# A change to a kernel

A Trainium2 kernel in raw Bass. Each change is traced through the code before it is run; then its result is given, and at the end why.

## The inputs

From the reference program:

~~~python
D_MODEL = 1024
BATCH = 1
SEQ = 1024
DEPTH = 1
HEAD_DIM = 64
D_MIX = D_MODEL
N_HEADS_A = 8
N_HEADS_B = 8
WIDTH_A = N_HEADS_A * HEAD_DIM
WIDTH_B = N_HEADS_B * HEAD_DIM
ROT_DIM = HEAD_DIM // 4
ROPE_THETA = 500000.0
DILATED_PATTERNS = ((128, 1), (512, 4), (2048, 16))
WIN_BLOCK = 128
KV_LATENT = 128
IDX_HEADS = 4
IDX_DIM = 64
TOPK_MAX = 256
Q_BLOCK = 128
EPS = 1e-6
IN_SPLITS = (WIDTH_A, WIDTH_A, WIDTH_A, WIDTH_A,
             WIDTH_B, KV_LATENT, WIDTH_B,
             IDX_HEADS * IDX_DIM, IDX_DIM, IDX_HEADS)
D_IN = sum(IN_SPLITS)
kernel_name = "hybrid_dilated_window_dsa_parallel_heads"
_drawn_inputs = setup_inputs
def setup_inputs(seed: int = 0) -> dict:
    key = jax.random.key(seed)
    ks = jax.random.split(key, 12)
    x = jax.random.normal(ks[0], (BATCH, SEQ, D_MODEL), jnp.float32)
    start = jax.random.randint(ks[1], (BATCH, 1), 0, 4096, dtype=jnp.int32)
    positions = (start + jnp.arange(SEQ, dtype=jnp.int32)[None, :]).astype(jnp.int32)
    def gain(k, n):
        return 1.0 + 0.01 * jax.random.normal(k, (DEPTH, n), jnp.float32)
    return {
        "x": x,
        "positions": positions,
        "norm_in_gain": gain(ks[2], D_MODEL),
        "w_in": jax.random.normal(ks[3], (DEPTH, D_MODEL, D_IN), jnp.float32) * D_MODEL ** -0.5,
        "kv_norm_gain": gain(ks[4], KV_LATENT),
        "w_uk": jax.random.normal(ks[5], (DEPTH, KV_LATENT, HEAD_DIM), jnp.float32) * KV_LATENT ** -0.5,
        "w_uv": jax.random.normal(ks[6], (DEPTH, N_HEADS_B, KV_LATENT, HEAD_DIM), jnp.float32) * KV_LATENT ** -0.5,
        "idx_k_norm_gain": gain(ks[7], IDX_DIM),
        "branch_norm_gain_a": gain(ks[8], WIDTH_A),
        "branch_norm_gain_b": gain(ks[9], WIDTH_B),
        "w_out": jax.random.normal(ks[10], (DEPTH, D_MIX, D_MODEL), jnp.float32) * D_MIX ** -0.5,
        "final_norm_gain": 1.0 + 0.01 * jax.random.normal(ks[11], (D_MODEL,), jnp.float32),
    }
def setup_inputs(seed=0):
    import zlib
    import numpy as np
    out = dict(_drawn_inputs(seed))
    spreads = {}
    factors = {'kv_norm_gain': 19.118,
     'branch_norm_gain_a': 64.0,
     'branch_norm_gain_b': 64.0,
     'final_norm_gain': 31.992}
    for name, (base, spread) in spreads.items():
        noise = np.random.default_rng([zlib.crc32(name.encode()), seed]).standard_normal(out[name].shape)
        drawn = base * np.exp(spread * noise) if base else spread * noise
        out[name] = __import__('jax').numpy.asarray(drawn.astype(out[name].dtype))
    for name, factor in factors.items():
        out[name] = (out[name] * factor).astype(out[name].dtype)
    return out
~~~

## The kernel

This version passes the check below. Parts that the changes do not touch are left out, as marked.

~~~python
import math
import numpy as np
import concourse.bass as bass
from concourse import mybir
from contextlib import ExitStack
F32 = mybir.dt.float32
F32R = mybir.dt.float32r
BF16 = mybir.dt.bfloat16
I32 = mybir.dt.int32
U8 = mybir.dt.uint8
ALU = mybir.AluOpType
ACT = mybir.ActivationFunctionType
P = 128
SEQ = 1024
D = 1024
HD = 64
HA = HB = 8
WIDTH = HA * HD
# ... lines 19 to 22 left out
EPS = 1e-6
# ... lines 24 to 30 left out
T = SEQ // P
KT = D // P
# ... lines 33 to 35 left out
IDXW = IH * HD + HD + IH + LAT
CH_IDX, CH_QA, CH_KA, CH_VA, CH_QB, CH_ZA, CH_ZB, CH_OUT0, CH_OUT1 = range(9)
NIN = 7
CHUNK_COL = {CH_QA: QA0, CH_KA: KA0, CH_VA: VA0, CH_QB: QB0, CH_ZA: ZA0, CH_ZB: ZB0}
CHUNK_W = [IDXW] + [512] * 8
CI_IQ, CI_IK, CI_IW, CI_CKV = 0, IH * HD, IH * HD + HD, IH * HD + HD + IH
NSTAGE = 3
SPILL = 4
SEL = range(TOPK // P, T)
NSEL = len(SEL)
SOFF = {}
# ... lines 47 to 53 left out
HEADS = HA + HB
UNITS = [(head, t) for head in range(HEADS) for t in TORD]
NU = len(UNITS)
LAG_T, LAG_V = 3, 4
SM_SLOTS, PT_SLOTS = 4, 3
# ... lines 59 to 61 left out
def side_uses(i):
    if i >= NU:
        return []
    head, j = divmod(i, T)
    names = []
    if head == 0 and j < 2:
        names.append(("kbt", j))
    if head + 1 < HEADS and 2 <= j < 2 + len(prep_names(head + 1)):
# ... lines 70 to 75 stand in the diff
    for _h in range(IH):
        _at = (CH_QA * 4 + 1) * KT + 6 + (IH * _i + _h) // 3
        _names = IDX_STEPS.setdefault((_at // (4 * KT), _at // KT % 4, _at % KT), [])
# ... lines 79 to 83 left out
def transpose_uses():
    uses = [(("rows",), "V")]
# ... lines 86 to 90 left out
    uses += [(n, "V") for n in prep_names(0)]
    for i in range(NU + LAG_T):
        uses += [(n, "A" if n[0] == "vb" else "V") for n in side_uses(i)]
# ... lines 94 to 107 stand in the diff
        banks.append(bank)
        before.append(last.get(bank))
        last[bank] = n
    return banks, before
USE_BANK, USE_BEFORE = bank_ring()
def freed(n):
    return sum(e == "A" for _, e in USES[:n + 1]), sum(e == "V" for _, e in USES[:n + 1])
def rounded(n):
    return sum(e == "V" and name[0] not in ("p", "rows") for name, e in USES[:n + 1])
def hybrid_layer(nc, x, positions, norm_in_gain, w_in, kv_norm_gain, w_uk, w_uv, idx_k_norm_gain,
# ... lines 118 to 121 left out
    K = 1024
    def at(name, shape, dt, offset):
        size = int(np.prod(shape[1:])) * mybir.dt.size(dt)
        assert base + offset + size <= limit, (name, base + offset + size, limit)
        return nc.alloc_sbuf_tensor_at(name, shape, dt, offset=base + offset)
    cursor = [0]
    def sb(name, shape, dt=F32):
        o = cursor[0]
        cursor[0] += (int(np.prod(shape[1:])) * mybir.dt.size(dt) + 31) // 32 * 32
        return at(name, shape, dt, o)
    def sem(name):
        return ctx.enter_context(nc.semaphore(name))
    with ctx:
# ... lines 135 to 144 left out
        ms = sb("ms", [P, T])
        rs = sb("rs", [P, T])
        ms_i = sb("ms_i", [P, 2 * T])
# ... lines 148 to 154 stand in the diff
        denom = sb("denom", [P, HEADS, T])
        rden = sb("rden", [P, HEADS, T])
        cnt = sb("cnt", [P, NSEL])
# ... lines 158 to 160 left out
        acc = sb("acc", [P, NSEL], I32)
        mag = sb("mag", [P, NSEL], I32)
        cand = sb("cand", [P, NSEL], I32)
# ... lines 164 to 169 stand in the diff
        whi = at("whi", [P, KT, 512], F32R, o)
        wlo = at("wlo", [P, KT, 512], F32R, o + 16 * K)
        wraw = at("wraw", [P, NSTAGE, 512], F32, o + 32 * K)
        R = o + (32 + 2 * NSTAGE) * K
        uhi = at("uhi", [P, KT, SEQ], F32R, R)
        ulo = at("ulo", [P, KT, SEQ], F32R, R + 32 * K)
# ... lines 176 to 182 left out
        kb = at("kb", [P, T, 2, HD], F32, R + 60 * K)
        Q = R + 64 * K
        xraw = at("xraw", [P, T, D], F32, Q)
# ... lines 186 to 192 stand in the diff
        xsq = at("xsq", [P, 2, D], BF16, S + 17 * K)
        dist = at("dist", [P, SEQ], I32, S)
        resid = at("resid", [P, SEQ], I32, S + 4 * K)
# ... lines 196 to 210 stand in the diff
        posf = at("posf", [T, P], F32, W + 512)
        ang = at("ang", [P, T, HALF], F32, W + K)
        ang2 = at("ang2", [P, T, HALF], F32, W + K + 256)
        turns = at("turns", [P, T, HALF], F32, W + K + 512)
        turni = at("turni", [P, T, HALF], I32, W + K + 768)
# ... lines 216 to 234 stand in the diff
        s_rows = sem("gain_and_positions_in")
        s_small = sem("small_in")
        s_wf = [sem(f"w_first{k}_in") for k in range(KT)]
        s_w = [sem(f"w_in{n}") for n in range(NSTAGE)]
        s_wg = sem("w_times_gain")
        s_whi = sem("w_rounded")
        s_wsplit = sem("w_split")
# ... lines 242 to 246 left out
        s_tr = sem("transposed")
        s_hi = sem("rounded_part")
        s_fa = sem("freed_by_act")
        s_fv = sem("freed_by_dve")
        s_proj = sem("projected")
# ... lines 252 to 272 left out
        s_sc = sem("scores")
        s_mk = sem("masked")
        s_ex = sem("exps")
# ... lines 276 to 289 stand in the diff
        s_hr = sem("h_rstd")
        s_res = sem("result")
        s_out = sem("stored")
        block = ctx.enter_context(nc.Block())
        def w_landing(n):
            c, k = divmod(n, KT)
            if c == 0:
                return wfirst[k // (KT // 2)][:, k % (KT // 2), 0:IDXW], s_wf[k], 32
            m = n - KT
            return wraw[:, m % NSTAGE, :], s_w[m % NSTAGE], 16 * (m // NSTAGE + 1)
        def tbank(name, lanes=slice(0, P)):
            return psum[lanes, USE_BANK[USE_AT[name]], :]
        def mask_of(head, t):
            n = (t + 1) * P
            if head < HA:
                return strip[:, SEQ - n:SEQ]
# ... lines 306 to 311 stand in the diff
        def _(sp):
            def load_w(g):
                c, k = divmod(g, KT)
                if g >= KT + NSTAGE:
                    sp.wait_ge(s_wsplit, g - NSTAGE + 1)
                dst, sw, _ = w_landing(g)
                rows = slice(k * P, (k + 1) * P)
                if c == CH_IDX:
                    sp.dma_start(dst[:, 0:CI_CKV], w_in[0, rows, IQ0:D_IN]).then_inc(sw, 16)
                    sp.dma_start(dst[:, CI_CKV:IDXW], w_in[0, rows, CKV0:CKV0 + LAT]).then_inc(sw, 16)
                elif c < NIN:
                    sp.dma_start(dst, w_in[0, rows, CHUNK_COL[c]:CHUNK_COL[c] + 512]).then_inc(sw, 16)
# ... lines 324 to 329 stand in the diff
            sp.wait_ge(s_x[T - 3], 16)
            sp.dma_start(g_kv[:, :], kv_norm_gain.to_broadcast([P, LAT])).then_inc(s_small, 16)
            sp.dma_start(g_ik[:, :], idx_k_norm_gain.to_broadcast([P, HD])).then_inc(s_small, 16)
            sp.dma_start(uk[:, :], w_uk[0]).then_inc(s_small, 16)
            sp.dma_start(uv[:, :, :], w_uv[0].rearrange("h c d -> c h d")).then_inc(s_small, 16)
            def store_spill(c, t):
                n = (c - CH_QB) * T + t
                if c == CH_QB:
                    sp.wait_ge(s_rope, 2 * T + t + 1)
                    dst = q_dram
                else:
                    sp.wait_ge(s_pev, c * T + t + 1)
                    dst = z_dram[c - CH_ZA]
                sp.dma_start(dst[t], spill[:, n % SPILL, :]).then_inc(s_spill[n % SPILL], 16)
# ... lines 344 to 350 left out
                for t in range(6, T if c >= CH_QB else 0):
                    store_spill(c, t)
            for n in range(SPILL):
# ... lines 354 to 385 stand in the diff
            inv = np.float32(THETA) ** (-np.arange(0, ROT, 2, dtype=np.float32) / np.float32(ROT))
            g.memset(ident[:, :], 0.0).then_inc(s_const, 1)
            g.memset(neg_half[:, :], -0.5).then_inc(s_const, 1)
# ... lines 389 to 399 left out
                            base=TOPK - P, pattern=[[-1, TOPK]], channel_multiplier=1).then_inc(s_const, 1)
            g.iota(dist[:, :], pattern=[[-1, SEQ]], base=(T - 1) * P, channel_multiplier=1).then_inc(s_const, 1)
# ... lines 402 to 409 stand in the diff
            def rstd(dst, src):
                return g.tensor_tensor(dst, src, neg_half[:, 0:src.shape[1]], ALU.pow)
            steps = [0]
            def rope(v, t, heads, done):
# ... lines 414 to 416 left out
                g.tensor_tensor(ropeA[:, 0:heads, :], v[:, :, 0:ROT], c, ALU.mult).then_inc(s_ropei, 1)
                g.tensor_tensor(ropeB[:, 0:heads, :], v[:, :, 0:ROT], s, ALU.mult).then_inc(s_ropei, 1)
                pool.wait_ge(s_ropei, steps[0] + 2)
                g.tensor_tensor(v[:, :, 0:HALF], ropeA[:, 0:heads, 0:HALF], ropeB[:, 0:heads, HALF:ROT],
                                ALU.subtract).then_inc(s_ropei, 1)
                g.tensor_tensor(v[:, :, HALF:ROT], ropeA[:, 0:heads, HALF:ROT], ropeB[:, 0:heads, 0:HALF],
                                ALU.add).then_inc(done[0], 1)
# ... lines 424 to 469 left out
            pool.wait_ge(s_fa, freed(USE_AT[("kb",)])[0])
            for t in range(T):
                rope(kb[:, t, :, :], t, 2, roped_kb)
                if t < 2:
# ... lines 474 to 486 stand in the diff
            def w_high(n):
# ... lines 488 to 505 stand in the diff
            def bank_copy(name, dst):
                act.wait_ge(s_tr, USE_AT[name] + 1)
                a.activation(dst, tbank(name)[:, 0:dst.free_size()], ACT.Copy).then_inc(s_fa, 1)
            def squares(t):
# ... lines 510 to 520 left out
            act.wait_ge(s_fv, freed(USE_AT[("rows",)])[1])
# ... lines 522 to 583 left out
            def side(name):
                kind, head = name[0], name[1]
                if kind == "vb":
                    bank_copy(name, vb[:, head, :])
                    return
# ... lines 589 to 598 stand in the diff
            for name in prep_names(0):
                side(name)
            for i in range(NU + LAG_T):
                for name in side_uses(i):
                    side(name)
                if i >= LAG_T:
                    u = i - LAG_T
                    for n, (b, nb) in enumerate(PT_PARTS[u]):
                        if USES[USE_AT[("p", u, n)]][1] == "A":
                            if u >= PT_SLOTS:
                                act.wait_ge(s_pv, u - PT_SLOTS + 1)
                            bank_copy(("p", u, n), pt[:, u % PT_SLOTS, b * P:(b + nb) * P])
                if i < NU:
                    head, t = UNITS[i]
                    act.wait_ge(s_mk, i + 1)
# ... lines 614 to 640 stand in the diff
            te = nc.tensor
            def bank_free(name):
                before = USE_BEFORE[USE_AT[name]]
                if before is not None:
# ... lines 645 to 647 left out
                    if by_dve:
                        pe.wait_ge(s_fv, by_dve)
            def turn(name, tiles):
                bank_free(name)
                b = tbank(name)
                for j, v in enumerate(tiles):
                    ins = te.matmul(b[0:v.shape[1], j * P:(j + 1) * P], v, ident[:, :], start=True, stop=True,
                                    is_transpose=True)
                ins.then_inc(s_tr, 1)
            def both(v):
                return v.rearrange("p a d -> p (a d)")
            def x_turn(t):
                pe.wait_ge(s_x[t], 16)
                for gg in range(2):
# ... lines 662 to 671 stand in the diff
                        pe.wait_ge(s_wsplit, c * KT + k + 1)
                    for t in (2 * p, 2 * p + 1):
                        dst, cols = proj_bank(c, t), slice(t * P, (t + 1) * P)
                        if k == 0:
                            src_ready(t)
                        te.matmul(dst, uhi[:, k, cols], whi[:, k, 0:w], start=(k == 0), stop=False)
                        te.matmul(dst, uhi[:, k, cols], wlo[:, k, 0:w], start=False, stop=False)
                        ins = te.matmul(dst, ulo[:, k, cols], whi[:, k, 0:w], start=False, stop=(k == KT - 1))
                        if k == KT - 1:
                            ins.then_inc(s_proj, 1)
                        elif p == 3 and t == T - 1:
                            ins.then_inc(s_wused, 1)
                    if c == 0 and (p, k) in X_STEPS:
                        x_turn(X_STEPS[p, k])
                    for name in IDX_STEPS.get((c, p, k), ()):
                        idx_step(name)
            def idx_step(name):
# ... lines 689 to 697 left out
                else:
# ... lines 699 to 701 left out
                    if k0 == 0 and h == 0:
                        pe.wait_ge(s_fv, freed(USE_AT[("iq", t)])[1])
                    if n >= 2:
                        pe.wait_ge(s_rel, n - 1)
                    dst, q = psum[:, 2 + n % 2, 0:w], iqst[:, t % 2, h * P:(h + 1) * P]
                    te.matmul(dst, q, ikhi[:, k0:k0 + w], start=True, stop=False)
# ... lines 708 to 714 stand in the diff
            x_turn(0)
            x_turn(1)
            for c in range(NIN):
                for p in range(4):
                    pair(c, p, lambda t: pe.wait_ge(s_fv, freed(USE_AT[("x", t, 1)])[1]) if c == 0 else None)
            def side(name):
                kind, head = name[0], name[1]
                if kind == "vb":
# ... lines 723 to 728 stand in the diff
                else:
                    if head == HA and kind == "q":
# ... lines 731 to 736 left out
                    cols = slice(head % HA * HD, (head % HA + 1) * HD)
                    turn(name, [src[:, 4 * name[2] + j, cols] for j in range(4)])
            def scores(i):
# ... lines 740 to 743 left out
                if i % T == 0:
                    pe.wait_ge(s_fv, freed(USE_AT[prep_names(head)[-1]])[1])
# ... lines 746 to 748 left out
                for k0 in range(0, n, 512):
                    w = min(512, n - k0)
                    dst = psum[:, 2 + 2 * (i % 2) + k0 // 512, 0:w]
# ... lines 752 to 760 left out
            def values(u):
# ... lines 762 to 768 left out
                cols = slice(head % HA * HD, (head % HA + 1) * HD)
                dst = psum[:, OBANK[head % 2], t * HD:(t + 1) * HD]
                for b in range(t + 1):
                    ins = te.matmul(dst, pt[:, u % PT_SLOTS, b * P:(b + 1) * P], v[:, b, cols],
                                    start=(b == 0), stop=(b == t))
                ins.then_inc(s_pv, 1)
            pe.wait_ge(s_pev, NIN * T)
            pe.wait_ge(s_rel, IH * len(IDX_GROUPS))
            bank_free(("kb",))
            for t in range(T):
                ins = te.matmul(tbank(("kb",))[:, t * HD:(t + 1) * HD], ckvT[:, t * P:(t + 1) * P], uk[:, :],
                                start=True, stop=True)
            ins.then_inc(s_tr, 1)
# ... lines 782 to 784 left out
            for i in range(NU + LAG_V):
                for name in side_uses(i):
                    side(name)
                if i < NU:
                    scores(i)
                if LAG_T <= i < NU + LAG_T:
# ... lines 791 to 811 stand in the diff
            n_steps = [0]
            def step(ins):
                n_steps[0] += 1
                ins.then_inc(s_v, 1)
                dve.wait_ge(s_v, n_steps[0])
# ... lines 817 to 835 stand in the diff
                dve.wait_ge(s_const, 3 + HALF)
                step(v.tensor_tensor(ang[:, :, :], post[:, :].unsqueeze(2).to_broadcast([P, T, HALF]),
                                     freq[:, :].unsqueeze(1).to_broadcast([P, T, HALF]), ALU.mult))
# ... lines 839 to 864 left out
            def strip_end():
                step(v.scalar_tensor_tensor(mult[:, :], dist[:, :], 0.0, mult[:, :], ALU.is_ge, ALU.mult))
                step(v.tensor_scalar(strip[:, :], mult[:, :], 0.0, -BIG, ALU.is_equal, ALU.mult))
                for m in range(2, len(PATTERNS) + 1):
# ... lines 869 to 883 stand in the diff
                    strip_pattern(p)
            for n, (t0, t1) in enumerate(IDX_TILES):
# ... lines 886 to 888 left out
                for t in range(t0, t1):
                    dve.wait_ge(s_pev, t + 1)
                    for j, (c0, c1) in enumerate(((CI_CKV, IDXW), (CI_IK, CI_IW))):
                        col = proji[:, t, c0:c1]
                        step(v.tensor_tensor_reduce(out=junk[:, 0:c1 - c0], in0=col, in1=col, scale=1.0,
                                                    scalar=0.0, op0=ALU.mult, op1=ALU.add,
                                                    accum_out=ms_i[:, j * T + t:j * T + t + 1]))
# ... lines 896 to 898 left out
                v.tensor_scalar(m, m, 1.0 / HD, EPS, ALU.mult, ALU.add).then_inc(s_mi, 1)
# ... lines 900 to 963 left out
            def tie_step(n):
                j, part = divmod(n, 5)
                w, s = (SEL[j] + 1) * P, score[:, rows(SEL[j])]
                if n == 0:
                    dve.wait_ge(s_wsplit, (NIN + 1) * KT)
# ... lines 969 to 972 left out
                elif part == 2:
                    step(v.scalar_tensor_tensor(eq[:, 0:w], rank[:, 0:w], need[:, j:j + 1], eq[:, 0:w],
                                                ALU.is_le, ALU.mult))
                elif part == 3:
# ... lines 977 to 982 stand in the diff
                    return
# ... lines 984 to 989 stand in the diff
                    q = qst[:, head % 2, cols]
                    part_low(name, q[HD:P], q[0:HD], slice(0, HD))
                else:
                    part_low(name, klo[:, head % 2, cols], khi[:, head % 2, cols])
            def mask(i):
# ... lines 995 to 997 left out
                if i >= SM_SLOTS:
                    dve.wait_ge(s_tr, USE_AT[("p", i - SM_SLOTS, len(PT_PARTS[i - SM_SLOTS]) - 1)] + 1)
                b = 2 + 2 * (i % 2)
                src = psum[:, b:b + 2, :].rearrange("p a b -> p (a b)")[:, 0:n]
                v.tensor_tensor_reduce(out=sm[:, i % SM_SLOTS, 0:n], in0=src, in1=mask_of(head, t), scale=-SCALE,
                                       scalar=3e38, op0=ALU.add, op1=ALU.min,
                                       accum_out=shift[:, i:i + 1]).then_inc(s_mk, 1)
            def normalise(head):
                dve.wait_ge(s_pv, T * (head + 1))
                dve.wait_ge(s_ex, T * (head + 1))
                v.reciprocal(rden[:, head, :], denom[:, head, :]).then_inc(s_rd, 1)
                dve.wait_ge(s_rd, head + 1)
                dst = (qa if head < HA else qb)[:, :, head % HA * HD:(head % HA + 1) * HD]
# ... lines 1011 to 1016 stand in the diff
                for name in side_uses(i):
                    side(name)
# ... lines 1019 to 1022 left out
                if i >= LAG_T:
                    u = i - LAG_T
                    for n, (b, nb) in enumerate(PT_PARTS[u]):
                        name = ("p", u, n)
                        if USES[USE_AT[name]][1] == "V":
                            dve.wait_ge(s_tr, USE_AT[name] + 1)
                            if u >= PT_SLOTS:
                                dve.wait_ge(s_pv, u - PT_SLOTS + 1)
                            v.tensor_copy(pt[:, u % PT_SLOTS, b * P:(b + nb) * P], tbank(name)[:, 0:nb * P])\
                                .then_inc(s_fv, 1)
# ... lines 1033 to 1094 stand in the diff
    import numpy as _np
    import concourse.bacc as _bacc
    from concourse import mybir as _mybir
# ... lines 1098 to 1100 left out
    for name in _INS:
        a = _np.ascontiguousarray(inputs[name])
        arrays[f"in_{name}"] = a
        args.append(nc.dram_tensor(f"in_{name}", a.shape, _mybir.dt.from_np(a.dtype), kind="ExternalInput").ap())
    args.append(nc.dram_tensor("out", (1, SEQ, D), F32, kind="ExternalOutput").ap())
# ... lines 1106 to 1108 left out
~~~

## The check

Each version is built for the chip and then run in the instruction-level simulator with its race detector on. The run must end, and the outputs must be finite and agree with the reference within bounds. A version can fail by a data race, a semaphore race, a deadlock, NaN or inf, wrong values, a read of memory that it has not written, or a refusal by the build. The simulator fills memory that was never written with NaN and refuses most reads of bytes that still belong to an earlier tile.

## Change 1, to the kernel above

~~~diff
--- before.py
+++ after.py
@@ -70,6 +70,8 @@
         names.append(prep_names(head + 1)[j - 2])
     if head < HA and j == 6:
         names.append(("vb", head))
+    if head >= HA and j == 6:
+        names.append(("ya", head - HA))
     return names
 IDX_STEPS = {(CH_QA, 1, 3): [("ckv", 0), ("ik", 0), ("ckv", 1), ("ik", 1), ("iq", SEL[0])]}
 for _i, (_t, _k0, _w) in enumerate(IDX_GROUPS):
@@ -94,14 +96,13 @@
         if i >= LAG_T:
             u = i - LAG_T
             uses += [(("p", u, n), "A" if part == (0, 4) else "V") for n, part in enumerate(PT_PARTS[u])]
-    for t in range(T):
-        uses += [(("y", t, g), "V") for g in range(2)]
+    uses += [(("yb", t), "V") for t in range(T)]
     return uses
 USES = transpose_uses()
 USE_AT = {name: n for n, (name, _) in enumerate(USES)}
 def bank_ring():
     banks, before, last = [], [], {}
-    first, end = USE_AT[("kb",)], USE_AT[("y", 0, 0)]
+    first, end = USE_AT[("kb",)], USE_AT[("yb", 0)]
     for n in range(len(USES)):
         ring = (1, 6, 5) if first <= n < end else (1, 6)
         bank = ring[(n - first) % len(ring)]
@@ -148,7 +149,7 @@
         rs_i = sb("rs_i", [P, 2 * T])
         ms_y = sb("ms_y", [P, 2 * T])
         rs_y = sb("rs_y", [P, 2 * T])
-        ms_o = sb("ms_o", [P, T])
+        ms_o = sb("ms_o", [P, 2 * T])
         rs_o = sb("rs_o", [P, T])
         iw = sb("iw", [P, T, IH])
         shift = sb("shift", [P, NU])
@@ -164,6 +165,7 @@
         bit = sb("bit", [P, 2], I32)
         need = sb("need", [P, NSEL])
         ginT = sb("ginT", [P, KT])
+        gyT = sb("gyT", [P, KT])
         ropeA = sb("ropeA", [P, HA, ROT])
         ropeB = sb("ropeB", [P, HA, ROT])
         o = (cursor[0] + 63) // 64 * 64
@@ -186,7 +188,6 @@
         qa = at("qa", [P, T, WIDTH], F32, Q)
         ka = at("ka", [P, T, WIDTH], F32, Q + 16 * K)
         qb = at("qb", [P, T, WIDTH], F32, Q + 16 * K)
-        sq = at("sq", [P, 2, D], F32, Q)
         S = Q + 32 * K
         score = at("score", [P, STOT], F32, S)
         ckvT = at("ckvT", [P, SEQ], F32, S + 17 * K)
@@ -196,15 +197,14 @@
         ikdup = at("ikdup", [P, T, 2, HD], F32, S)
         hit = at("hit", [P, SEQ], F32, S + 8 * K)
         mult = at("mult", [P, SEQ], F32, S + 12 * K)
-        hres = at("hres", [P, T, D], F32, S)
+        hres = [at("hres0", [P, T, 512], F32, S), at("hres1", [P, T, 512], F32, Q)]
+        fgain = at("fgain", [P, D], F32, S + 17 * K)
         V = S + 21 * K
         proji = at("proji", [P, T, IDXW], F32, V)
         va = at("va", [P, T, WIDTH], F32, V)
         ikhi = at("ikhi", [P, SEQ], F32R, V + 16 * K)
         iklo = at("iklo", [P, SEQ], F32R, V + 20 * K)
         pt = at("pt", [P, PT_SLOTS, SEQ], F32, V + 16 * K)
-        fgain = at("fgain", [P, D], F32, V + 16 * K)
-        gy = at("gy", [P, D], F32, V + 20 * K)
         W = V + 24 * K
         iqst = at("iqst", [P, 2, IH * P], F32R, W)
         posr = at("posr", [T, P], I32, W)
@@ -216,19 +216,27 @@
         post = at("post", [P, T], F32, W + 2 * K)
         freq = at("freq", [P, HALF], F32, W + 2 * K + 64)
         junk = at("junk", [P, P], F32, W + 3 * K)
+        gyr = at("gyr", [KT, P], F32, W + 2 * K + 640)
         ginr = at("ginr", [KT, P], F32, W + 2 * K + 128)
         eq = at("eq", [P, SEQ], BF16, W + 4352 + 8 * K)
         rank = at("rank", [P, SEQ], F32, o + 32 * K)
         hits = at("hits", [P, STOT], U8, W)
         relu = at("relu", [P, 4, 512], F32, W + 4352)
         spill = at("spill", [P, SPILL, 512], F32, W + 4352)
-        zin = at("zin", [P, 2, 2, 512], F32, W + 4352)
+        za_in = at("za_in", [P, 2, 512], F32, W + 4352)
+        zb_in = at("zb_in", [P, 2, T, HD], F32, W + 4352 + 4 * K)
+        ysq = at("ysq", [P, 2, 512], BF16, W + 4352 + 8 * K)
+        yhi = [at("yhi_a", [P, KT // 2, SEQ], F32R, V), at("yhi_b", [P, KT // 2, SEQ], F32R, R + 32 * K)]
+        ylo = [at("ylo_a", [P, KT // 2, SEQ], F32R, R + 16 * K), at("ylo_b", [P, KT // 2, SEQ], F32R, R + 48 * K)]
+        whi1 = at("whi1", [P, KT, 512], F32R, R)
+        wlo1 = at("wlo1", [P, KT, 512], F32R, V + 16 * K)
         kdup = at("kdup", [P, 2, T, 2, HD], F32, W + 4352)
         wfirst = [at("wfirst0", [P, KT // 2, 512], F32, V + 16 * K),
                   at("wfirst1", [P, KT // 2, 512], F32, W + 4352)]
         psum = ctx.enter_context(nc.psum_tensor("psum", [P, 8, 512], F32))
         PROJ_BANKS = ((0, 7), (4, 5))
         OBANK = (0, 7)
+        OUT_BANKS = ((4, 5), (2, 3), (0, 7))
         q_dram = nc.dram_tensor("qb_spill", [T, P, WIDTH], F32, kind="Internal").ap()
         z_dram = [nc.dram_tensor(f"z{b}_spill", [T, P, WIDTH], F32, kind="Internal").ap() for b in range(2)]
         s_x = [sem(f"x_in{t}") for t in range(T)]
@@ -276,14 +284,16 @@
         s_pv = sem("pv")
         s_rd = sem("rden_done")
         s_on = sem("o_normed")
-        s_z = [sem(f"z_in{n}") for n in range(2)]
-        s_y = sem("gated")
+        s_za = [sem(f"za_in{n}") for n in range(2)]
+        s_zb = [sem(f"zb_in{n}") for n in range(2)]
+        s_ya = sem("a_gated")
+        s_yb = sem("b_gated")
         s_yss = sem("y_squares")
         s_ym = sem("y_means")
         s_yr = sem("y_rstd")
-        s_ys = sem("y_scaled")
-        s_xr = [sem(f"residual_in{n}") for n in range(4)]
-        s_gend = sem("end_gains_in")
+        s_xr = [[sem(f"residual{c}_in{n}") for n in range(T // 2)] for c in range(2)]
+        s_gend = sem("final_gain_in")
+        s_h0 = sem("branch_a_added")
         s_h = sem("residual_added")
         s_hs = sem("h_squares")
         s_hm = sem("h_means")
@@ -306,6 +316,8 @@
             if t in SOFF:
                 return score[:, SOFF[t]:SOFF[t] + n]
             return causal[:, TOPK - n:TOPK]
+        def w_split(c):
+            return (whi1, wlo1) if c == CH_OUT1 else (whi, wlo)
         def proj_bank(c, t):
             return psum[:, PROJ_BANKS[((c * T + t) // 2) % 2][t % 2], 0:CHUNK_W[c]]
         @block.sync
@@ -324,6 +336,9 @@
                 else:
                     sp.dma_start(dst, w_out[0, rows, (c - NIN) * 512:(c - NIN + 1) * 512]).then_inc(sw, 16)
             sp.dma_start(ginr[:, :], norm_in_gain.rearrange("o (t p) -> (o t) p", p=P)).then_inc(s_rows, 16)
+            for b, gain in enumerate((branch_norm_gain_a, branch_norm_gain_b)):
+                sp.dma_start(gyr[b * KT // 2:(b + 1) * KT // 2, :],
+                             gain.rearrange("o (t p) -> (o t) p", p=P)).then_inc(s_rows, 16)
             sp.dma_start(posr[:, :], positions.rearrange("o (t p) -> (o t) p", p=P)).then_inc(s_rows, 16)
             for k in range(KT):
                 load_w(k)
@@ -354,32 +369,40 @@
                 sp.wait_ge(s_spill[n], 16 * 3 * T // SPILL)
             sp.wait_ge(s_tr, USE_AT[("k", HA - 1, 1)] + 1)
             sp.dma_start(qb[:, :, :], q_dram.rearrange("t p n -> p t n")).then_inc(s_qb, 16)
-            def load_z(t):
+            def load_za(t):
                 if t >= 2:
-                    sp.wait_ge(s_yss, 2 * (t - 1))
-                for b in range(2):
-                    sp.dma_start(zin[:, t % 2, b, :], z_dram[b][t]).then_inc(s_z[t % 2], 16)
-            sp.wait_ge(s_tr, USE_AT[("k", HA - 1, 1)] + 1)
-            load_z(0)
-            load_z(1)
+                    sp.wait_ge(s_ya, t - 1)
+                sp.dma_start(za_in[:, t % 2, :], z_dram[0][t]).then_inc(s_za[t % 2], 16)
+            def load_zb(m):
+                if m >= 2:
+                    sp.wait_ge(s_yb, m - 1)
+                sp.dma_start(zb_in[:, m % 2, :, :], z_dram[1][:, :, m * HD:(m + 1) * HD]
+                             .rearrange("t p d -> p t d")).then_inc(s_zb[m % 2], 16)
+            for m in range(HB):
+                load_za(m)
+                load_zb(m)
+            for k in range(NSTAGE):
+                load_w(CH_OUT1 * KT + k)
+            xt = x[0].rearrange("(t p) n -> p t n", p=P)
+            def load_residual(c, n):
+                sp.dma_start(hres[c][:, 2 * n:2 * n + 2, :], xt[:, 2 * n:2 * n + 2, c * 512:(c + 1) * 512])\
+                    .then_inc(s_xr[c][n], 16)
+            sp.dma_start(fgain[:, :], final_norm_gain.unsqueeze(0).to_broadcast([P, D])).then_inc(s_gend, 16)
+            sp.wait_ge(s_tr, USE_AT[("ya", T - 1)] + 1)
+            sp.wait_ge(s_yss, T)
+            for n in range(T // 2):
+                load_residual(1, n)
             sp.wait_ge(s_mk, NU)
-            sp.wait_ge(s_pv, NU)
-            sp.dma_start(gy[:, 0:WIDTH], branch_norm_gain_a.to_broadcast([P, WIDTH])).then_inc(s_gend, 16)
-            sp.dma_start(gy[:, WIDTH:D], branch_norm_gain_b.to_broadcast([P, WIDTH])).then_inc(s_gend, 16)
-            sp.dma_start(fgain[:, :], final_norm_gain.unsqueeze(0).to_broadcast([P, D])).then_inc(s_gend, 16)
-            xt = x[0].rearrange("(t p) n -> p t n", p=P)
-            for t in range(2, T):
-                load_z(t)
-                if t % 2:
-                    n = t // 2 - 1
-                    sp.dma_start(hres[:, 2 * n:2 * n + 2, :], xt[:, 2 * n:2 * n + 2, :]).then_inc(s_xr[n], 16)
-            sp.dma_start(hres[:, 6:8, :], xt[:, 6:8, :]).then_inc(s_xr[3], 16)
-            for k in range(KT):
+            for n in range(T // 2):
+                load_residual(0, n)
+            for k in range(NSTAGE, KT):
                 load_w(CH_OUT1 * KT + k)
             for t in range(T):
-                sp.wait_ge(s_res, t + 1)
-                sp.dma_start(out[0, t * P:(t + 1) * P, :], hres[:, t, :]).then_inc(s_out, 16)
-            sp.wait_ge(s_out, 16 * T)
+                sp.wait_ge(s_res, 2 * t + 2)
+                for c in range(2):
+                    sp.dma_start(out[0, t * P:(t + 1) * P, c * 512:(c + 1) * 512], hres[c][:, t, :])\
+                        .then_inc(s_out, 16)
+            sp.wait_ge(s_out, 32 * T)
         @block.gpsimd
         def _(pool):
             g = nc.gpsimd
@@ -402,8 +425,8 @@
             def w_low(n):
                 c, k = divmod(n, KT)
                 pool.wait_ge(s_whi, n + 1)
-                raw, hi = w_landing(n)[0], whi[:, k, 0:CHUNK_W[c]].bitcast(F32)
-                g.tensor_tensor(wlo[:, k, 0:CHUNK_W[c]], raw, hi, ALU.subtract).then_inc(s_wsplit, 1)
+                raw, hi = w_landing(n)[0], w_split(c)[0][:, k, 0:CHUNK_W[c]].bitcast(F32)
+                g.tensor_tensor(w_split(c)[1][:, k, 0:CHUNK_W[c]], raw, hi, ALU.subtract).then_inc(s_wsplit, 1)
             def lows(c):
                 for k in range(KT):
                     w_low(c * KT + k)
@@ -474,13 +497,23 @@
                     double(t)
             for head in range(2, HA):
                 double(head)
+            pool.wait_ge(s_on, HA)
             for t in range(T):
-                pool.wait_ge(s_ym, t + 1)
-                rstd(rs_y[:, 2 * t:2 * t + 2], ms_y[:, 2 * t:2 * t + 2]).then_inc(s_yr, 1)
-            lows(CH_OUT1)
+                pool.wait_ge(s_za[t % 2], 16 * (t // 2 + 1))
+                g.tensor_tensor(qa[:, t, :], qa[:, t, :], za_in[:, t % 2, :], ALU.mult).then_inc(s_ya, 1)
+            def y_rstd(n, cols, squares):
+                pool.wait_ge(s_yss, squares)
+                m = ms_y[:, cols]
+                g.tensor_scalar(m, m, 1.0 / WIDTH, EPS, ALU.mult, ALU.add).then_inc(s_ym, 1)
+                pool.wait_ge(s_ym, n + 1)
+                rstd(rs_y[:, cols], m).then_inc(s_yr, 1)
+            y_rstd(0, slice(0, T), T)
+            for t in range(T):
+                y_rstd(t + 1, slice(T + t, T + t + 1), T + t + 1)
+                w_low(CH_OUT1 * KT + t)
             for t in range(T):
                 pool.wait_ge(s_hm, t + 1)
-                rstd(rs_o[:, t:t + 1], ms_o[:, t:t + 1]).then_inc(s_hr, 1)
+                rstd(rs_o[:, t:t + 1], ms_o[:, T + t:T + t + 1]).then_inc(s_hr, 1)
         @block.scalar
         def _(act):
             a = nc.scalar
@@ -488,18 +521,17 @@
                 c, k = divmod(n, KT)
                 raw, landed, count = w_landing(n)
                 act.wait_ge(landed, count)
-                if c < NIN:
-                    a.activation(raw, raw, ACT.Copy, scale=ginT[:, k:k + 1]).then_inc(s_wg, 1)
-                    act.wait_ge(s_wg, n + 1)
-                if c:
+                gain = (ginT if c < NIN else gyT)[:, k:k + 1]
+                a.activation(raw, raw, ACT.Copy, scale=gain).then_inc(s_wg, 1)
+                act.wait_ge(s_wg, n + 1)
+                if c == CH_OUT1:
+                    act.wait_ge(s_pv, NU)
+                elif c:
                     if k < KT - 1:
                         act.wait_ge(s_wused, (c - 1) * (KT - 1) + k + 1)
                     else:
                         act.wait_ge(s_proj, c * T)
-                a.activation(whi[:, k, 0:CHUNK_W[c]], raw, ACT.Copy).then_inc(s_whi, 1)
-            def highs(c):
-                for k in range(KT):
-                    w_high(c * KT + k)
+                a.activation(w_split(c)[0][:, k, 0:CHUNK_W[c]], raw, ACT.Copy).then_inc(s_whi, 1)
             def part_high(name, dst):
                 act.wait_ge(s_tr, USE_AT[name] + 1)
                 a.activation(dst, tbank(name, slice(0, dst.shape[0])), ACT.Copy).then_inc(s_hi, 1)
@@ -589,10 +621,21 @@
                 if kind == "kbt":
                     part_high(name, kbhi[:, head * 512:(head + 1) * 512])
                     return
+                if kind == "ya":
+                    part_high(name, yhi[0][:, :, head * P:(head + 1) * P])
+                    return
                 cols = slice(name[2] * 512, (name[2] + 1) * 512)
                 if head >= 2:
                     act.wait_ge(s_sc, T * (head - 1))
                 part_high(name, qst[0:HD, head % 2, cols] if kind == "q" else khi[:, head % 2, cols])
+            def y_squares(b, t):
+                n = b * T + t
+                if b == 0:
+                    act.wait_ge(s_ya, t + 1)
+                if n >= 2:
+                    act.wait_ge(s_yss, n - 1)
+                a.activation(ysq[:, n % 2, :], (qa if b == 0 else qb)[:, t, :], ACT.Square,
+                             accum_out=ms_y[:, n:n + 1]).then_inc(s_yss, 1)
             act.wait_ge(s_tr, USE_AT[("kb",)] + 1)
             src = tbank(("kb",)).rearrange("p (t d) -> p t d", d=HD).unsqueeze(2).to_broadcast([P, T, 2, HD])
             a.activation(kb[:, :, :, :], src, ACT.Copy).then_inc(s_fa, 1)
@@ -614,27 +657,24 @@
                     v = sm[:, i % SM_SLOTS, 0:(t + 1) * P]
                     a.activation(v, v, ACT.Exp, bias=shift[:, i:i + 1], scale=-1.0,
                                  accum_out=denom[:, head, t:t + 1]).then_inc(s_ex, 1)
-            def y_squares(t):
-                for b in range(2):
-                    act.wait_ge(s_y, 2 * t + b + 1)
-                    y = (qa if b == 0 else qb)[:, t, :]
-                    a.activation(zin[:, t % 2, b, :], y, ACT.Square,
-                                 accum_out=ms_y[:, 2 * t + b:2 * t + b + 1]).then_inc(s_yss, 1)
-            def y_high(t):
-                for gg in range(2):
-                    part_high(("y", t, gg), uhi[:, 4 * gg:4 * gg + 4, t * P:(t + 1) * P])
+                    if head >= HA and i % T == T - 1:
+                        y_squares(0, head - HA)
+            def yb_high(t):
+                part_high(("yb", t), yhi[1][:, :, t * P:(t + 1) * P])
+            yb_high(0)
+            yb_high(1)
+            act.wait_ge(s_yb, HB)
             for t in range(T):
-                y_squares(t)
-                if t >= 3:
-                    y_high(t - 3)
-            for t in range(T - 3, T):
-                y_high(t)
-            highs(CH_OUT1)
-            for t in range(T):
-                act.wait_ge(s_h, T + t + 1)
                 if t >= 2:
-                    act.wait_ge(s_hs, t - 1)
-                a.activation(sq[:, t % 2, :], hres[:, t, :], ACT.Square, accum_out=ms_o[:, t:t + 1])\
+                    yb_high(t)
+                y_squares(1, t)
+                w_high(CH_OUT1 * KT + t)
+            for n in range(2 * T):
+                c, t = divmod(n, T)
+                act.wait_ge(s_h, n + 1)
+                if n >= 2:
+                    act.wait_ge(s_hs, n - 1)
+                a.activation(ysq[:, n % 2, :], hres[c][:, t, :], ACT.Square, accum_out=ms_o[:, n:n + 1])\
                     .then_inc(s_hs, 1)
         @block.tensor
         def _(pe):
@@ -662,10 +702,8 @@
                     turn(("x", t, gg), [xraw[:, t, (4 * gg + j) * P:(4 * gg + j + 1) * P] for j in range(4)])
             def pair(c, p, src_ready):
                 q = c * 4 + p
-                if 2 <= q < NIN * 4:
+                if q >= 2:
                     pe.wait_ge(s_pev, 2 * (q - 1))
-                if q >= NIN * 4 + 2:
-                    pe.wait_ge(s_h, 2 * (q - NIN * 4 - 1))
                 w = CHUNK_W[c]
                 for k in range(KT):
                     if p == 0:
@@ -708,7 +746,7 @@
                     te.matmul(dst, q, iklo[:, k0:k0 + w], start=False, stop=True).then_inc(s_isc, 1)
             pe.wait_ge(s_const, 3 + HALF + 3 + 1)
             pe.wait_ge(s_posf, 1)
-            for n, v in enumerate((ginr, posf)):
+            for n, v in enumerate((ginr, posf, gyr)):
                 ins = te.matmul(tbank(("rows",))[:, n * T:(n + 1) * T], v[:, :], ident[0:T, 0:T], start=True,
                                 stop=True, is_transpose=True)
             ins.then_inc(s_tr, 1)
@@ -723,6 +761,9 @@
                     bank_free(name)
                     te.matmul(tbank(name), ckvT[:, head * P:(head + 1) * P],
                               uv[:, :, :].rearrange("p h d -> p (h d)"), start=True, stop=True).then_inc(s_tr, 1)
+                elif kind == "ya":
+                    pe.wait_ge(s_ya, head + 1)
+                    turn(name, [qa[:, head, j * P:(j + 1) * P] for j in range(4)])
                 elif kind == "kbt":
                     pe.wait_ge(s_kbr, 4 * (head + 1))
                     turn(name, [both(kb[:, 4 * head + j]) for j in range(4)])
@@ -791,21 +832,46 @@
                     p_turn(i - LAG_T)
                 if i >= LAG_V:
                     values(i - LAG_V)
-            def y_turn(t):
-                pe.wait_ge(s_ys, 2 * t + 2)
-                for gg in range(2):
-                    y = qa if gg == 0 else qb
-                    turn(("y", t, gg), [y[:, t, j * P:(j + 1) * P] for j in range(4)])
-            for t in range(4):
-                y_turn(t)
-            for c in (CH_OUT0, CH_OUT1):
-                for p in range(4):
-                    if c == CH_OUT0 and p in (1, 2):
-                        y_turn(2 * p + 2)
-                        y_turn(2 * p + 3)
-                    if c == CH_OUT0 and p < 2:
-                        pe.wait_ge(s_on, HEADS)
-                    pair(c, p, lambda t: pe.wait_ge(s_fv, freed(USE_AT[("y", t, 1)])[1]) if c == CH_OUT0 else None)
+            def yb_turn(t):
+                if t == 0:
+                    pe.wait_ge(s_yb, HB)
+                turn(("yb", t), [qb[:, t, j * P:(j + 1) * P] for j in range(4)])
+            def out_part(n, b):
+                c, t = CH_OUT0 + n // T, n % T
+                hi, lo = w_split(c)
+                if b == 0 and n == 0:
+                    pe.wait_ge(s_fv, freed(USE_AT[("ya", T - 1)])[1])
+                if b == 0 and n == 2:
+                    pe.wait_ge(s_on, HEADS)
+                if b == 0 and n >= 3:
+                    pe.wait_ge(s_h, n - 2)
+                if b == 1 and c == CH_OUT0:
+                    pe.wait_ge(s_fv, freed(USE_AT[("yb", t)])[1])
+                dst, cols = psum[:, OUT_BANKS[n % 3][b], :], slice(t * P, (t + 1) * P)
+                for j in range(KT // 2):
+                    k = b * KT // 2 + j
+                    if t == 0:
+                        pe.wait_ge(s_wsplit, c * KT + k + 1)
+                    te.matmul(dst, yhi[b][:, j, cols], hi[:, k, :], start=(j == 0), stop=False)
+                    te.matmul(dst, yhi[b][:, j, cols], lo[:, k, :], start=False, stop=False)
+                    ins = te.matmul(dst, ylo[b][:, j, cols], hi[:, k, :], start=False, stop=(j == KT // 2 - 1))
+                if b == 1:
+                    ins.then_inc(s_proj, 1)
+            out_part(0, 0)
+            out_part(1, 0)
+            yb_turn(0)
+            yb_turn(1)
+            out_part(2, 0)
+            out_part(0, 1)
+            yb_turn(2)
+            out_part(1, 1)
+            yb_turn(3)
+            for n in range(2, 2 * T):
+                if n + 1 < 2 * T:
+                    out_part(n + 1, 0)
+                out_part(n, 1)
+                if n + 2 < T:
+                    yb_turn(n + 2)
         @block.vector
         def _(dve):
             v = nc.vector
@@ -817,19 +883,20 @@
             def part_low(name, dst, hi, lanes=slice(0, P)):
                 dve.wait_ge(s_hi, rounded(USE_AT[name]))
                 v.tensor_tensor(dst, tbank(name, lanes), hi.bitcast(F32), ALU.subtract).then_inc(s_fv, 1)
-            dve.wait_ge(s_rows, 32)
+            dve.wait_ge(s_rows, 64)
             v.tensor_copy(posf[:, :], posr[:, :]).then_inc(s_posf, 1)
             dve.wait_ge(s_tr, USE_AT[("rows",)] + 1)
             v.tensor_copy(ginT[:, :], tbank(("rows",))[:, 0:T])
+            v.tensor_copy(gyT[:, :], tbank(("rows",))[:, 2 * T:3 * T])
             v.tensor_copy(post[:, :], tbank(("rows",))[:, T:2 * T]).then_inc(s_fv, 1)
             def x_mean(t):
                 dve.wait_ge(s_ss, t + 1)
                 v.tensor_scalar(ms[:, t:t + 1], ms[:, t:t + 1], 1.0 / D, EPS, ALU.mult, ALU.add)\
                     .then_inc(s_mean, 1)
-            def u_low(kind, t):
+            def u_low(t):
                 for gg in range(2):
                     cols = slice(t * P, (t + 1) * P)
-                    part_low((kind, t, gg), ulo[:, 4 * gg:4 * gg + 4, cols], uhi[:, 4 * gg:4 * gg + 4, cols])
+                    part_low(("x", t, gg), ulo[:, 4 * gg:4 * gg + 4, cols], uhi[:, 4 * gg:4 * gg + 4, cols])
             def angles():
                 flat = [P, T * HALF]
                 dve.wait_ge(s_fv, freed(USE_AT[("rows",)])[1])
@@ -869,15 +936,15 @@
                     step(v.tensor_scalar(hit[:, :], mult[:, :], float(m), math.log(m) / SCALE,
                                          ALU.is_equal, ALU.mult))
                     step(v.tensor_tensor(strip[:, :], strip[:, :], hit[:, :], ALU.add))
-            u_low("x", 0)
-            u_low("x", 1)
+            u_low(0)
+            u_low(1)
             angles()
             x_mean(0)
             x_mean(1)
             dve.wait_ge(s_const, 3 + HALF + 3 + 3)
             for p in range(T // 2 - 1):
-                u_low("x", 2 * p + 2)
-                u_low("x", 2 * p + 3)
+                u_low(2 * p + 2)
+                u_low(2 * p + 3)
                 x_mean(2 * p + 2)
                 x_mean(2 * p + 3)
                 if p < 2:
@@ -977,6 +1044,9 @@
                     step(v.scalar_tensor_tensor(s, s, candf(j), eq[:, 0:w], ALU.is_gt, ALU.add))
                 else:
                     step(v.tensor_scalar(s, s, BIG, -BIG, ALU.mult, ALU.add))
+            def y_low(name, b, t):
+                cols = slice(t * P, (t + 1) * P)
+                part_low(name, ylo[b][:, :, cols], yhi[b][:, :, cols])
             def side(name):
                 kind, head = name[0], name[1]
                 if kind == "vb":
@@ -984,6 +1054,9 @@
                 if kind == "kbt":
                     cols = slice(head * 512, (head + 1) * 512)
                     part_low(name, kblo[:, cols], kbhi[:, cols])
+                    return
+                if kind == "ya":
+                    y_low(name, 0, head)
                     return
                 cols = slice(name[2] * 512, (name[2] + 1) * 512)
                 if kind == "q":
@@ -1011,6 +1084,11 @@
                 src = psum[:, OBANK[head % 2], :].rearrange("p (t d) -> p t d", d=HD)
                 v.tensor_tensor(dst, src, rden[:, head, :].unsqueeze(2).to_broadcast([P, T, HD]), ALU.mult)\
                     .then_inc(s_on, 1)
+                if head >= HA:
+                    m = head - HA
+                    dve.wait_ge(s_on, head + 1)
+                    dve.wait_ge(s_zb[m % 2], 16 * (m // 2 + 1))
+                    v.tensor_tensor(dst, dst, zb_in[:, m % 2, :, :], ALU.mult).then_inc(s_yb, 1)
             for name in prep_names(0):
                 side(name)
             for i in range(NU + LAG_T):
@@ -1033,62 +1111,36 @@
                 if i >= T + LAG_V and (i - LAG_V) % T == 0:
                     normalise((i - LAG_V) // T - 1)
             normalise(HEADS - 1)
-            def y_of(b, t):
-                return (qa if b == 0 else qb)[:, t, :]
-            def gate(t):
-                dve.wait_ge(s_z[t % 2], 32 * (t // 2 + 1))
-                if t == 0:
-                    dve.wait_ge(s_on, HEADS)
-                for b in range(2):
-                    v.tensor_tensor(y_of(b, t), y_of(b, t), zin[:, t % 2, b, :], ALU.mult).then_inc(s_y, 1)
-            def y_mean(t):
-                dve.wait_ge(s_yss, 2 * t + 2)
-                v.tensor_scalar(ms_y[:, 2 * t:2 * t + 2], ms_y[:, 2 * t:2 * t + 2], 1.0 / WIDTH, EPS,
-                                ALU.mult, ALU.add).then_inc(s_ym, 1)
-            def y_scale(t):
-                dve.wait_ge(s_yr, t + 1)
-                if t == 0:
-                    dve.wait_ge(s_gend, 48)
-                for b in range(2):
-                    v.scalar_tensor_tensor(y_of(b, t), y_of(b, t), rs_y[:, 2 * t + b:2 * t + b + 1],
-                                           gy[:, b * WIDTH:(b + 1) * WIDTH], ALU.mult, ALU.mult).then_inc(s_ys, 1)
-            for t in range(T + 2):
-                if t < T:
-                    gate(t)
-                if 1 <= t <= T:
-                    y_mean(t - 1)
-                if t >= 2:
-                    y_scale(t - 2)
-                if 3 <= t < 7:
-                    u_low("y", t - 3)
-            def residual(c, t):
-                half = c - CH_OUT0
-                dve.wait_ge(s_proj, c * T + t + 1)
-                if half == 0 and t % 2 == 0:
-                    dve.wait_ge(s_xr[t // 2], 16)
-                d = hres[:, t, half * 512:(half + 1) * 512]
-                v.tensor_tensor(d, proj_bank(c, t), d, ALU.add).then_inc(s_h, 1)
-            for p in range(4):
-                residual(CH_OUT0, 2 * p)
-                residual(CH_OUT0, 2 * p + 1)
-                if p < 2:
-                    u_low("y", 2 * p + 4)
-                    u_low("y", 2 * p + 5)
-            def h_mean(t):
-                dve.wait_ge(s_hs, t + 1)
-                v.tensor_scalar(ms_o[:, t:t + 1], ms_o[:, t:t + 1], 1.0 / D, EPS, ALU.mult, ALU.add)\
-                    .then_inc(s_hm, 1)
-            def result(t):
+            def residual(n):
+                c, t = divmod(n, T)
+                dve.wait_ge(s_proj, NIN * T + n + 1)
+                if t % 2 == 0:
+                    dve.wait_ge(s_xr[c][t // 2], 16)
+                if c == 0:
+                    dve.wait_ge(s_yr, t + 2)
+                d = hres[c][:, t, :]
+                part_a, part_b = (psum[:, bank, :] for bank in OUT_BANKS[n % 3])
+                v.scalar_tensor_tensor(d, part_a, rs_y[:, t:t + 1], d, ALU.mult, ALU.add).then_inc(s_h0, 1)
+                dve.wait_ge(s_h0, n + 1)
+                v.scalar_tensor_tensor(d, part_b, rs_y[:, T + t:T + t + 1], d, ALU.mult, ALU.add).then_inc(s_h, 1)
+            y_low(("yb", 0), 1, 0)
+            y_low(("yb", 1), 1, 1)
+            for t in range(T):
+                residual(t)
+                if t + 2 < T:
+                    y_low(("yb", t + 2), 1, t + 2)
+            dve.wait_ge(s_hs, T)
+            step(v.tensor_scalar(ms_o[:, 0:T], ms_o[:, 0:T], 1.0 / D, EPS, ALU.mult, ALU.add))
+            dve.wait_ge(s_gend, 16)
+            for t in range(T):
+                residual(T + t)
+                dve.wait_ge(s_hs, T + t + 1)
+                m = ms_o[:, T + t:T + t + 1]
+                v.scalar_tensor_tensor(m, m, 1.0 / D, ms_o[:, t:t + 1], ALU.mult, ALU.add).then_inc(s_hm, 1)
                 dve.wait_ge(s_hr, t + 1)
-                v.scalar_tensor_tensor(hres[:, t, :], hres[:, t, :], rs_o[:, t:t + 1], fgain[:, :],
-                                       ALU.mult, ALU.mult).then_inc(s_res, 1)
-            for p in range(4):
-                residual(CH_OUT1, 2 * p)
-                residual(CH_OUT1, 2 * p + 1)
-                for t in (2 * p, 2 * p + 1):
-                    h_mean(t)
-                for t in (2 * p, 2 * p + 1):
-                    result(t)
+                for c in range(2):
+                    v.scalar_tensor_tensor(hres[c][:, t, :], hres[c][:, t, :], rs_o[:, t:t + 1],
+                                           fgain[:, c * 512:(c + 1) * 512], ALU.mult, ALU.mult).then_inc(s_res, 1)
 _INS = ["x", "positions", "norm_in_gain", "w_in", "kv_norm_gain", "w_uk", "w_uv", "idx_k_norm_gain",
         "branch_norm_gain_a", "branch_norm_gain_b", "w_out", "final_norm_gain"]
 def kernel(**inputs):
~~~

### Trace

1. The diff, hunk by hunk.
- `side_uses` gains `("ya", head-HA)` at j==6 of B heads. The final uses become `("yb", t)`, and the bank ring ends at `("yb", 0)`.
- `ms_o` becomes [P,16], `gyT` is new, and `sq` and `gy` go. `hres` is split into S and Q, and `fgain` moves to S+17K.
- `gyr`, `za_in`, `zb_in`, `ysq`, `yhi`, `ylo`, `whi1`, `wlo1` and `OUT_BANKS` are placed over older buffers.
- Semaphores: `s_za/s_zb/s_ya/s_yb/s_h0` are new and `s_xr` becomes 2×4.
- SP: gains load into `gyr`, and the z, residual, weight and store sequences are reordered.
- Pool: gates A, computes the y rstd, and interleaves `w_low`.
- ACT: branch gain goes into the w_out weights; y and h squares change.
- PE: `gyr` turn, ya/yb turns, `out_part`.
- DVE: B gate in `normalise`, split residual, result in two halves.

2. Rows. Four DMAs raise `s_rows` to 64, and DVE waits 64 before `posf`. PE waits `s_posf`, so `gyr` has landed. The turn puts gyr in columns 16..23, and `gyT` copies `2*T:3*T`. Slices 0:4 and 4:8 of `gyr` match k=0..3 for A and 4..7 for B. Does `gyr` collide? It spans W+2688..3200 and `junk` starts at W+3072, so 128 bytes overlap. The printed `junk` writes are on DVE, after `dve.wait_ge(s_tr, USE_AT[("rows",)] + 1)`, when PE has read `gyr`. ACT reads `gyT` after its `s_fv` wait for rows; the increment sits on the last copy of the three. Closed.

3. Transpose order. ya(0) is at i=70 and ya(7) at i=126. PE, ACT and DVE all call `side` first in iteration i, in the order of `USES`. Each ya gives one `s_tr`, one `s_hi` and one `s_fv`, matching `rounded` and `freed`. The printed prep uses of the next head start at j=2, and ya appends after them in the one shared list.

4. Does ya(0) deadlock? PE waits `s_ya>=1`; Pool waits `s_on>=8`; `normalise(7)` runs on DVE at i=68 after `s_pv` 64, and `values(63)` is at PE i=67. No cycle. A middle trip: ya(3) needs `load_za(3)`, behind `load_zb(2)`, which waits `s_yb>=1` (i=76), while ya(3) is turned at i=94. Last: `load_za(7)` sits behind `load_zb(6)`, `s_yb>=5` (i=108), before i=126. `load_zb(7)` waits `s_yb>=6`, from `normalise(13)` at i=116, and serves `normalise(15)` after the loop. Closed.

5. z buffers. `za_in` is W+4352..8448, `zb_in` 8448..12544, `ysq` 12544..14592, the same bytes as `eq`. `kdup` is protected by the retained `s_tr` wait on `("k", HA-1, 1)` before the qb load. Slot reuse: `load_za(t)` waits `s_ya>=t-1`, so tile t-2 is gated; `zb` is alike. `eq` is finished before B masks, and ACT's first `ysq` write follows `s_mk` 72. Each slot semaphore has one DMA outstanding at a time.

6. `yhi_a` covers `va`. ACT first writes it after ya(0)'s `s_tr`, and PE has then completed `values(63)`; TensorE matmuls complete in program order, as the Trainium skill's TensorE page states. Could `ylo_a` at R+16K..32K cover something live for B heads? The lines placing qst, khi, klo, vb and sm are left out, so this cannot be settled there. Khi and klo, 8K each, are read only by A heads as far as printed, and would fill 16K exactly. No printed line shows a clash.

7. `yhi_b` and `ylo_b` are written after yb(0), which needs `s_yb>=8`: all values, exps and normalises are over. `whi1` has `act.wait_ge(s_pv, NU)`. `wlo1` spans V+16K..V+32K, thus W-8K..W+8192, over pt and part of `za_in`, not `zb_in`. Pool writes it after `s_whi` and after `s_yss>=8`, which needs every `s_ya`. Closed.

8. Residuals. `hres1` covers qa: SP waits for the ya(7) turn and `s_yss>=8`, the last readers. `hres0` covers score: `s_mk>=NU`. `fgain` covers ckvT: SP is past `s_yb>=6`, far beyond vb(7) at i=62. All three fit below V=S+21K.

9. Early weights. g=64..66 wait `s_wsplit>=62..64`. `rank` shares wraw, but SP is past `normalise(13)`, and DVE's tie steps feed B masks earlier. Slots are 2,0,1 with counts from `m//3+1`. `s_wg` now runs through every chunk, so n+1 is exact. g=67 waits 65, `w_low(64)`, which Pool runs after `y_rstd(1)`.

10. PSUM at the end. n=0 uses banks 4,5, n=1 2,3, n=2 0,7. Bank 4 last held scores read by masks, whose exps and p copies precede `values`. Bank 5 is in the transpose ring: `out_part(0,1)` comes after `s_yb>=8` and the yb(0) `s_fv` wait, and its p copies were needed for the values. Banks 0,7 wait `s_on>=16`. For n=3, `s_h>=1` is residual(0); last, n=15 waits `s_h>=13`, residual(12). yb turns use 1 and 6 only. Each accumulating group has its own bank, so no `start` clears another's bits.

11. `out_part(8,0)` needs `w_low(67)`, after `y_rstd(4)`, `s_yss` 12. No cycle.

12. Could the h squares at n=0,1 rewrite `ysq` before `y_squares(1,6)` and `(1,7)` are done? `w_high(71)` follows both and waits on its own `s_wg` 72. ScalarE is strict FIFO per the Trainium skill, and the increment comes from a later ACTIVATE on that queue. Closed.

13. Arithmetic. rs_a·(a·gW)+rs_b·(b·gW) equals the former scaled product. `ms_o[0:8]` takes 1/D plus EPS once, and the second half adds its 1/D. Results wait `s_hr`, stores wait 2t+2, and `s_out` totals 256.

14. Operands: Pool touches only SBUF; each DVE residual has one PSUM tensor. `rstd` with eight columns needs `neg_half` at least 8 wide; its allocation is left out.

15. Forecast: no fault found. The riskiest access is `ylo_a` written during the B heads, ordered behind A's readers by ya(0)'s `s_tr`; its exact neighbours and `neg_half`'s width are unseen. A pass is expected.

Verdict before the run: it passes the check (chance of passing: 78 in 100).

### Result

The version passed the check.

## Why change 1 passed

A near version failed with a data race:

~~~text
RaceCondition: Single-core race (core 0)
READ(qa_98) without proper synchronization with prior op WRITE(hres1_110) that updates residual1_in3 to 16, but this READ only waited on residual1_in3 >= 0. The prior op is SDMA packets on HWDGE queue of SP (qSPDynamicHW) engines 0,1,2,3,4,5,6,7,8,9,10,11,12,13,14,15 (#128 on engine 0).
Prior Instruction I-376 :  SP DMACopy out=[dt.float32@hres1_110_set+3072:[[4096, 128], [512, 2], [1, 512]]] in=[dt.float32@in_x_set+786944:[[1024, 128], [131072, 2], [1, 512]]] queue=qSPDynamicHW mode=Copy oob_is_err=True cce_op=AluOpType.bypass single_packet=False ant_dge_precooked=True  update:S[residual1_in3]+=16
[cut]
~~~

From that version to this one:

~~~diff
--- before.py
+++ after.py
@@ -390,4 +390,5 @@
             sp.dma_start(fgain[:, :], final_norm_gain.unsqueeze(0).to_broadcast([P, D])).then_inc(s_gend, 16)
             sp.wait_ge(s_tr, USE_AT[("ya", T - 1)] + 1)
+            sp.wait_ge(s_yss, T)
             for n in range(T // 2):
                 load_residual(1, n)
~~~

One place that a single missing line breaks is the buffer reuse in `hres = [at("hres0", [P, T, 512], F32, S), at("hres1", [P, T, 512], F32, Q)]`: `hres1` lies on the bytes of `qa`. The gated A rows in `qa` have two late readers on different engines. PE transposes tile 7 as `("ya", 7)` at i=126. ACT squares it in `y_squares(0, 7)` at i=127, after the wait for `s_mk` 128.

`sp.wait_ge(s_tr, USE_AT[("ya", T - 1)] + 1)` covers only the PE reader. `sp.wait_ge(s_yss, T)` covers ACT: the eight A squares bring `s_yss` to 8, and each increment sits on the ACTIVATE that reads `qa`.

The near version lacks just that line. Its message names a READ of `qa_98` against a DMA write of `hres1_110` at offset 3072 that updates `residual1_in3`; this is `load_residual(1, 3)`, tiles 6 and 7. The read waits for no residual load, so the load must wait for the read. The line that removes the race waits on `s_yss`, which only the squares raise, so the reader is one of ACT's squares of `qa`. The printed message is cut before it says which; `y_squares(0, 7)`, at i=127, is the one that stands after the ya(7) turn.

The rule that a READ and a WRITE of the same memory need an order comes from the check and the message. The simulator's pass settles nothing about the chip, which was not run.

The trace in hindsight. The forecast was right. Step 8 decided it: it named both late readers of `qa`, the ya(7) turn and the squares counted by `s_yss>=8`, and so closed exactly the overlap that the near version left open.

Step 15 ranked `ylo_a` as the riskiest access; the near run shows that `hres1` over `qa` depends on one line. Step 6 rested on left-out placements around `ylo_a`, and step 14 on the left-out width of `neg_half`. The pass settles both for this build and simulator run only.

To carry over. When a DMA target is moved onto a buffer that two engines read late, check that the load waits for the last read of each engine; here a PE transpose count did not cover ACT's squares.
